# A change to a kernel

A Trainium2 kernel in raw Bass. Each change is traced through the code before it is run; then its result is given, and at the end why.

## The inputs

From the reference program:

~~~python
D_MODEL = 1024
BATCH = 1
SEQ = 512
DEPTH = 1
MIX_WIDTH = D_MODEL
HEAD_DIM = 64
NSA_HEADS = 8
NSA_KV_GROUPS = 2
HEADS_PER_GROUP = NSA_HEADS // NSA_KV_GROUPS
NSA_WIDTH = NSA_HEADS * HEAD_DIM
KV_WIDTH = NSA_KV_GROUPS * HEAD_DIM
CONV_WIDTH = MIX_WIDTH - NSA_WIDTH
CONV_GROUPS = CONV_WIDTH // HEAD_DIM
CONV_K = 3
CMP_STRIDE = 16
CMP_BLOCK = 2 * CMP_STRIDE
CMP_HIDDEN = 128
SLC_BLOCK = 64
SLC_TOPK = 8
WINDOW = 256
Q_BLOCK = 64
FORCE_BONUS = 1.0e4
N_BUCKETS = 32
MAX_DISTANCE = 128
MEM_HEADS = 4
MEM_HEAD_DIM = 64
MEM_WIDTH = MEM_HEADS * MEM_HEAD_DIM
MEM_LEN = 256
FFN_HIDDEN = -(-8 * D_MODEL // (3 * 256)) * 256
RMS_EPS = 1e-6
NEG_INF = -1e30
IN_SIZES = (NSA_WIDTH,) + (KV_WIDTH,) * 6 + (3 * NSA_HEADS,) + (CONV_WIDTH,) * 3
IN_WIDTH = sum(IN_SIZES)
IN_SPLITS = tuple(int(s) for s in np.cumsum(IN_SIZES)[:-1])
CHUNK = 64
LEFT_CHUNKS = 8
A_HEADS = 8
A_HEAD_DIM = 64
A_WIDTH = A_HEADS * A_HEAD_DIM
REL_CLIP = 128
B_HEADS = 4
B_HEAD_DIM = 128
def setup_inputs(seed=0):
    out = dict(first_inputs(seed))
    for name, value in second_inputs(seed + 1).items():
        if name != "x":
            out[name + "_2"] = value
    return out
def setup_inputs(seed=0):
    import zlib
    import numpy as np
    out = dict(_drawn_inputs(seed))
    spreads = {}
    factors = {'b_ada_2': 6.157,
     'norm1_g_2': 8.0,
     'conv_w_2': 4.907,
     'conv_b_2': 64.0,
     'b_igate_2': 64.0,
     'b_fgate_2': 5.329,
     'rel_bias_2': 8.0,
     'mlstm_norm_g_2': 22.005,
     'norm2_g_2': 8.0,
     'final_g_2': 7.875}
    for name, (base, spread) in spreads.items():
        noise = np.random.default_rng([zlib.crc32(name.encode()), seed]).standard_normal(out[name].shape)
        drawn = base * np.exp(spread * noise) if base else spread * noise
        out[name] = __import__('jax').numpy.asarray(drawn.astype(out[name].dtype))
    for name, factor in factors.items():
        out[name] = (out[name] * factor).astype(out[name].dtype)
    return out
~~~

## The kernel

This version passes the check below. Parts that the changes do not touch are left out, as marked.

~~~python
from contextlib import ExitStack
import math
import numpy as np
import concourse.bass as bass
from concourse import mybir
F32 = mybir.dt.float32
F32R = mybir.dt.float32r
U32 = mybir.dt.uint32
ALU = mybir.AluOpType
ACT = mybir.ActivationFunctionType
AX = mybir.AxisListType
P = 128
T = 512
NT = T // P
D = 1024
KD = D // P
NH, HD = 8, 64
# ... lines 18 to 59 left out
N_SMALL = small_columns()
C_ID, C_ONE, C_IOTA, C_SEL, C_TRI, C_ROW = 0, 128, 256, 384, 896, 1024
# ... lines 62 to 96 left out
    out.append(tile_k(i["w_out"][0]))
# ... lines 98 to 162 left out
def build(nc, weights, x_in, mem_in, smalls_in, consts_in, sel_in, win_in, cmp_in, band_in, out):
    ctx = ExitStack()
    with ctx:
        def sb(name, shape, dt=F32):
            return ctx.enter_context(nc.sbuf_tensor(name, shape, dt))
        def sem(name):
            return ctx.enter_context(nc.semaphore(name))
# ... lines 170 to 177 left out
        small = sb("small", [P, N_SMALL])
# ... lines 179 to 200 left out
        prob = at(0, 4, T)
        probT = at(2048, 2, T)
        least = at(3072, 96)
        total = at(3168, 96)
# ... lines 205 to 210 left out
        bias_sel = at(17472, NH, T)
        bias_win = at(21568, NH, 384)
        bias_cmp = at(24640, NH, NT, 32)
# ... lines 214 to 226 left out
        q_split = split("late_queries_split", h_base, 0, NH, 2 * P)
# ... lines 228 to 249 left out
        bias_band = at(17920, NH, T)
# ... lines 251 to 304 left out
        bank = [ctx.enter_context(nc.psum_tensor(f"bank{n}", [P, T], F32)) for n in range(6)]
# ... lines 306 to 310 left out
        ident = const[:, C_ID:C_ID + P]
        ones = const[:, C_ONE:C_ONE + P]
        iota = const[:, C_IOTA:C_IOTA + P]
        rowmask = const[:, C_ROW:C_ROW + 1]
# ... lines 315 to 320 stand in the diff
        rcol_done = sem("token_columns_done")
        rcol_ready = sem("token_columns_ready")
        ff_silu = sem("ff_silu")
# ... lines 324 to 349 left out
        dve_chain = sem("dve_chain")
# ... lines 351 to 355 left out
        logits_ready = sem("logits_ready")
        qk_done = sem("qk_done")
        prob_ready = sem("prob_ready")
        prob_turned = sem("prob_turned")
        probT_ready = sem("probT_ready")
        pv_done = sem("pv_done")
        head_out = sem("head_group_out")
        cmp_logits = sem("cmp_logits")
        cmp_shifted = sem("cmp_shifted")
        cmp_prob = sem("cmp_prob")
# ... lines 366 to 457 left out
        first, takers, bank_of, tile_of, tiles_ = {}, "", [], [], 0
# ... lines 459 to 464 left out
        assert tiles_ == KINDS.count("S")
# ... lines 466 to 500 left out
        U_WIN, U_SEL, U_MEM, U_BAND = 0, 32, 64, 80
        G_WIN, G_CMP, G_SEL, G_MEM, G_BAND, GROUPS = 0, 4, 8, 12, 16, 20
        S_BANK = (0, 1, 6, 7)
        def nsa_unit(i):
            return i // NH, (i % NH) // 2 + 4 * (i % 2)
        def win_blocks(i):
            return min(i // NH + 1, 3)
        def causal_blocks(i):
            return i // NH + 1
# ... lines 510 to 612 left out
        def _(pool):
            flat_biases = [b.rearrange("p a b -> p (a b)")[:, n:n + D] for b in (bias_win, bias_sel)
                           for n in range(0, NH * b.shape[2], D)]
# ... lines 616 to 620 left out
            def add_square(idx, k):
# ... lines 622 to 631 left out
                nc.gpsimd.tensor_tensor(sum_, before, sq[:, n % 2, :], ALU.add).then_inc(sq_summed, 1)
            half = [slice(g * HD, (g + 1) * HD) for g in range(2)]
            def attention_parts():
                pool.wait_ge(logits_ready, U_WIN + 18)
# ... lines 636 to 639 left out
                for n in range(NH):
# ... lines 641 to 647 left out
            def memory_squares():
                pool.wait_ge(mem_loaded, 16)
                nc.gpsimd.tensor_tensor(mem_acc, memT[:, 0, :], memT[:, 0, :], ALU.mult).then_inc(mem_squared, 1)
                for k in range(1, KD):
# ... lines 652 to 654 left out
                    last = nc.gpsimd.tensor_tensor(mem_acc, mem_acc, mem_sq, ALU.add)
                    last.then_inc(mem_squared if k < KD - 1 else sq_ready, 1)
            def add_chunks(n, y):
                pool.wait_ge(y_scaled, len(BY_POOL) * (n + 1))
                pool.wait_ge(rstd_for_pool, n + 1)
                for i, k in enumerate(BY_POOL):
                    nc.gpsimd.tensor_tensor(y[:, k, :], y[:, k, :], rstd[:, :], ALU.mult).then_inc(y_multiplied, 1)
                    pool.wait_ge(y_multiplied, len(BY_POOL) * n + i + 1)
                    nc.gpsimd.tensor_tensor(xT[:, k, :], xT[:, k, :], y[:, k, :], ALU.add).then_inc(y_added, 1)
            count = 0
            for n, kind in enumerate(KINDS):
                if kind != "S":
                    continue
# ... lines 668 to 671 left out
                if count == tile_of[first["w_out"]] + 2:
                    attention_parts()
# ... lines 674 to 678 left out
                for idx, name in POOLED.items():
                    for k in range(1, KD - 1):
                        if tile_of[first[name] + k] + 2 == count:
                            add_square(idx, k)
                if count == tile_of[first["ffn"] + 1] + 1:
                    add_chunks(0, yT)
                if count == tile_of[first["cv2"] + 1] + 1:
# ... lines 686 to 709 left out
        @block.scalar
        def _(act_e):
            a = nc.scalar
            def link(ins, n=[0]):
# ... lines 714 to 723 stand in the diff
                if n >= 2:
                    act_e.wait_ge(sq_summed, n - 1)
                a.activation(sq[:, n % 2, 0:free], src(k), ACT.Square).then_inc(sq_ready, 1)
            def root(idx, width, free=T):
# ... lines 728 to 730 left out
                link(a.activation(rms[:, 0:free], bank[7][:, 0:free], ACT.Ln, bias=eps[:, 0:1], scale=1.0 / width))
                if idx in ADDS:
                    a.activation(bank[6][:, :], rms[:, :], ACT.Exp, scale=-0.5).then_inc(rstd_ready, 1)
                    if idx in SHARED:
                        a.activation(rstd[:, :], rms[:, :], ACT.Exp, scale=-0.5).then_inc(rstd_for_pool, 1)
                    return
                a.activation(rstd[:, 0:free], rms[:, 0:free], ACT.Exp, scale=-0.5).then_inc(rstd_ready, 1)
# ... lines 738 to 755 left out
            def high(name, k, dst, free=T, shift=None):
                n = split_base[name] + k
                act_e.wait_ge(full_ready, full_base[name] + k + 1)
                if shift is not None:
                    a.activation(dst, whole(n)[:, 0:free], ACT.Identity, bias=shift(k)).then_inc(high_ready, 1)
                    return
                a.activation(dst, whole(n)[:, 0:free], ACT.Copy).then_inc(high_ready, 1)
            def raw_high(idx, k, gain):
                a.activation(h_split[:, 0, k, :], xT[:, k, :], ACT.Copy, scale=gain(k)).then_inc(high_ready, 1)
# ... lines 765 to 767 left out
            split_tiles = [n for n, kind in enumerate(KINDS) if kind == "S"]
            w_count = [0]
            def weight_high(j, ahead=1):
                upto = tile_of[j] + 1
                if ahead and upto < len(split_tiles) and split_tiles[upto] <= split_tiles[upto - 1] + 4:
                    upto += 1
                cast_upto(upto)
            def cast_upto(upto):
                while w_count[0] < min(upto, len(split_tiles)):
                    s = w_count[0]
                    w_count[0] += 1
                    n = split_tiles[s]
                    act_e.wait_ge(tile_loaded[n % RING], 16 * (n // RING + 1))
                    if s - 2 in last_job:
                        act_e.wait_ge(proj_done, last_job[s - 2] + 1)
                    elif s >= 2:
                        act_e.wait_ge(w_used, s - 1)
                    a.activation(w_split[:, s % 2, 0, :], ring[:, n % RING, :], ACT.Copy).then_inc(w_high, 1)
            def take(j, dst, func=ACT.Copy, scale=1.0, m=P, n=T, bias=0.0):
                weight_high(j)
                act_e.wait_ge(proj_done, j + 1)
                return a.activation(dst, bank[bank_of[j]][0:m, 0:n], func, scale=scale, bias=bias).then_inc(evac_act, 1)
            def take_whole(n, dst):
                weight_high(first[WHOLE[n]])
                act_e.wait_ge(whole_scaled, n + 1)
                a.activation(dst, bank[2][:, :], ACT.Identity, bias=whole_bias[:, n:n + 1]).then_inc(evac_act, 1)
            def exponential(u0, i, blocks, col):
                u, w = u0 + i, P * blocks(i)
                act_e.wait_ge(logits_ready, u + 1)
                a.activation(prob[:, u % 4, 0:w], prob[:, u % 4, 0:w], ACT.Exp, scale=-1.0,
                             bias=least[:, col(i):col(i) + 1],
                             accum_out=total[:, col(i):col(i) + 1]).then_inc(prob_ready, 1)
            def softmax(u0, units, blocks, col, after=None, begun=0):
                for pair in range(units // 2 + 1):
                    for half in range(2):
                        i = 2 * pair + half
                        if begun <= i < units:
                            exponential(u0, i, blocks, col)
                        i -= 2
                        if i >= 0:
                            u, w = u0 + i, P * blocks(i)
                            act_e.wait_ge(prob_turned, u + 1)
                            if u >= 2:
                                act_e.wait_ge(pv_done, u - 1)
                            a.activation(probT[:, u % 2, 0:w], bank[2 + u % 2][:, 0:w],
                                         ACT.Copy).then_inc(probT_ready, 1)
                    if after:
                        after(pair)
# ... lines 816 to 822 stand in the diff
                square(0, k, lambda k: xT[:, k, :])
                if k == 4:
                    weight_high(first["qk"] + 1, ahead=0)
            root(0, D)
            act_e.dma_start(bias_sel, sel_in.rearrange("p (a b) -> p a b", a=NH)).then_inc(bias_loaded, 16)
            act_e.dma_start(bias_win, win_in.rearrange("p (a b) -> p a b", a=NH)).then_inc(bias_loaded, 16)
            act_e.dma_start(bias_cmp, cmp_in.rearrange("p (a b c) -> p a b c", a=NH, b=NT)).then_inc(bias_loaded, 16)
            for k in range(8):
                weight_high(first["qk"] + k)
            j = first["conv"]
            for k in range(5):
                weight_high(j + k)
            act_e.wait_ge(cmp_zeroed, 1)
            for kv in range(2):
# ... lines 837 to 840 left out
                if kv == 0:
                    a.activation(hid[:, :, 0:NCMP], hidden_[:, 0:2], ACT.Gelu_apprx_tanh,
                                 bias=pe_sum[:, 0:1]).then_inc(cmp_gelu, 1)
                else:
                    a.activation(hid_four[:, :, :, 0:NCMP], hidden_[:, 0:2].unsqueeze(2).to_broadcast([P, 2, 4, NCMP]),
                                 ACT.Gelu_apprx_tanh, bias=pe_sum[:, 1:2]).then_inc(cmp_gelu, 1)
            weight_high(j + 5)
# ... lines 848 to 855 left out
            for k in range(6, 12):
                weight_high(j + k)
# ... lines 858 to 864 left out
            weight_high(j, ahead=0)
# ... lines 866 to 868 left out
            win_col = lambda i: i // NH * NH + nsa_unit(i)[1]
            for i in range(2):
                exponential(U_WIN, i, win_blocks, win_col)
            act_e.wait_ge(rcol_ready, 1)
            for t in range(NT):
                take(j + t, vtok[:, t, :], n=408, scale=rcol[:, t:t + 1])
            act_e.wait_ge(*taken(j + 3))
            a.activation(gsig, vtok[:, :, 384:408], ACT.Exp, scale=-1.0).then_inc(gates_exp, 1)
            def beside_window(pair):
                if pair == 2:
                    act_e.dma_start(memT, mem_in.rearrange("k p m -> p k m")).then_inc(mem_loaded, 16)
                    weight_high(first["w_out"])
# ... lines 881 to 887 stand in the diff
                if t >= 2:
# ... lines 889 to 894 stand in the diff
                a.activation(sq[:, 0, :], o_tok[:, t, :], ACT.Square,
                             accum_out=o_mean[:, 0, t:t + 1]).then_inc(o_square, 1)
            def beside_selected(pair):
                if pair % 3 == 0 and pair // 3 - 1 in range(4):
# ... lines 899 to 906 stand in the diff
            act_e.wait_ge(o_square, NT)
            link(a.activation(o_mean[:, 1, :], o_mean[:, 0, :], ACT.Ln, bias=eps[:, 0:1], scale=1.0 / 512))
            a.activation(o_mean[:, 1, :], o_mean[:, 1, :], ACT.Exp, scale=-0.5).then_inc(o_rms, 1)
            for c in range(4):
                act_e.wait_ge(o_turned, c + 1)
                a.activation(merged[:, 0, c, :], bank[(6, 7, 2, 3)[c]][:, :], ACT.Copy,
                             scale=sm("gn_nsa", c)).then_inc(o_high, 1)
            def memory_highs(k):
# ... lines 915 to 921 stand in the diff
            take_and_norm(3, "w_out", yT, between=memory_highs)
            for k in range(2):
                take(first["mk"] + k, mk[:, k, :], n=NM)
            weight_high(first["mv"], ahead=0)
# ... lines 926 to 932 left out
            cast_upto(tile_of[first["mq"]] + 1)
# ... lines 934 to 937 left out
            weight_high(first["mq"])
# ... lines 939 to 943 left out
            weight_high(first["mo"])
            softmax(U_MEM, 16, lambda i: 2, lambda i: i)
            highs("om", om_split)
            def scale_for_pool(idx, y, gain, k):
                if k in BY_POOL:
                    act_e.wait_ge(sq_ready, norm_base[idx] + k + 1)
                    a.activation(y[:, k, :], y[:, k, :], ACT.Copy, scale=sm(gain, k)).then_inc(y_scaled, 1)
            def after_output(k):
                scale_for_pool(5, yT, "norm3", k)
                if k == KD - 1:
                    weight_high(first["ffn"] + 1)
# ... lines 955 to 961 left out
            cast_upto(tile_of[first["ffn"] + 1] + 2)
            for m in range(KF):
                j = first["ffn"] + 2 * m
                weight_high(j)
                act_e.wait_ge(*taken(j))
                a.activation(ff_gate[:, m % 2, :], ff_gate[:, m % 2, :], ACT.Silu).then_inc(ff_silu, 1)
                weight_high(j + 1)
# ... lines 969 to 977 left out
            act_e.dma_start(bias_band, band_in.rearrange("p (a b) -> p a b", a=NH)).then_inc(band_loaded, 16)
            weight_high(first["cv2"] + 1)
            norm(8, lambda k: xT[:, k, :], D, ready=lambda k: chunk_added(7, k))
            highs(8, h_split, shift=lambda k: mod[:, k:k + 1])
            def conv2_silu(k):
                act_e.wait_ge(conv2_acc, k + 1)
                a.activation(cv2[:, k, :], conv_acc[:, k % 2, :], ACT.Silu,
                             bias=sm("conv_b2", k)).then_inc(conv2_ready, 1)
# ... lines 986 to 992 left out
            take(first["if"], row_i, ACT.Identity, m=BH, bias=sm("b_if", 0, 1, BH))
            cast_upto(tile_of[first["vb"]])
# ... lines 995 to 998 left out
            for t in range(NT):
                j = first["vb"] + t
                weight_high(j)
# ... lines 1002 to 1004 left out
            cast_upto(tile_of[first["vb"]] + 3)
            act_e.wait_ge(f_row, 1)
            link(a.activation(row_a, row_f, ACT.Abs))
            link(a.activation(row_a, row_a, ACT.Exp, scale=-1.0))
            a.activation(row_a, row_a, ACT.Ln, bias=eps[0:BH, 1:2]).then_inc(rows_ln, 1)
            for t in range(NT):
                take(first["va"] + t, va[:, t, :])
                if t == 0:
                    act_e.wait_ge(rows_m, 1)
                    a.activation(row_f, row_f, ACT.Exp, scale=-1.0).then_inc(rows_exp, 1)
# ... lines 1015 to 1020 left out
            def head_inverse(h):
                mean, inverse = den[:, 4 * h:4 * h + 4], den[:, 16 + 4 * h:20 + 4 * h]
                act_e.wait_ge(hb_sq, h + 1)
                link(a.activation(inverse, mean, ACT.Ln, bias=eps[:, 0:1], scale=1.0 / P))
                a.activation(inverse, inverse, ACT.Exp, scale=-0.5).then_inc(hb_inverse, 1)
            def decay(i):
# ... lines 1027 to 1032 left out
                last = a.activation(wdec[:, i % 2, 0:P], wdiag[:, i % 2, :], ACT.Exp, scale=-1.0, bias=b_s)
                if w > P:
                    last = a.activation(wdec[:, i % 2, P:w], mrow[h % 2][:, (s + 1) * P:T], ACT.Exp,
                                        scale=-1.0, bias=b_s)
# ... lines 1037 to 1066 left out
            for i in range(2):
                exponential(U_BAND, i, causal_blocks, lambda i: i)
            take(first["qk2"] + 7, qk2[:, 7, :])
            weight_high(first["branch"])
            softmax(U_BAND, 32, causal_blocks, lambda i: i, begun=2)
            weight_high(first["branch"] + 2, ahead=0)
            highs("ya", ya_split)
            for m in range(KD):
                j = first["branch"] + 4 * m
                for g in range(2):
                    jg = j + g
                    weight_high(jg)
# ... lines 1079 to 1083 left out
            weight_high(first["w_out2"], ahead=0)
            high("y2", KD - 1, y2_split[:, 0, KD - 1, :])
            log_exp_table()
            for k in range(KD):
                weight_high(first["w_out2"] + k)
                if k == KD - 1:
                    weight_high(first["pq"] + 1)
# ... lines 1091 to 1140 left out
            for e in range(NE):
# ... lines 1142 to 1145 left out
                if e == FIRST_SPREAD - 3:
                    act_e.wait_ge(best_ready, 1)
                    a.activation(expd, expd, ACT.Exp).then_inc(best_exp, 1)
# ... lines 1149 to 1175 left out
        def _(dve):
            v = nc.vector
            chain = [0]
            def link(ins):
                chain[0] += 1
                ins.then_inc(dve_chain, 1)
                dve.wait_ge(dve_chain, chain[0])
            v.memset(rms[:, :], 0.0).then_inc(zeroed, 1)
            v.memset(eps[:, 0:1], EPS).then_inc(dve_chain, 1)
# ... lines 1185 to 1191 stand in the diff
                make(k, whole(n)[:, 0:free]).then_inc(full_ready, 1)
            def low(name, k, dst, free=T, shift=None):
                n = split_base[name] + k
                dve.wait_ge(high_ready, n + 1)
                if shift is not None:
                    v.scalar_tensor_tensor(out=dst(1), in0=whole(n)[:, 0:free], scalar=shift(k), in1=dst(0),
                                           op0=ALU.add, op1=ALU.subtract).then_inc(low_ready, 1)
# ... lines 1199 to 1206 left out
            def norm(idx, src, dst, gain, free=T, shift=None, add=False):
# ... lines 1208 to 1214 left out
                for k in range(NORMS[idx]):
                    one = v.scalar_tensor_tensor(out=src(k) if add else dst(k), in0=src(k), scalar=gain(k),
                                                 in1=rstd[:, 0:free], op0=ALU.mult, op1=ALU.mult)
                    if add:
                        link(one)
                        v.tensor_tensor(dst(k), dst(k), src(k), ALU.add).then_inc(normed, 1)
                    else:
                        one.then_inc(normed, 1)
            def times_gain(tile_, gain, done):
                dve.wait_ge(tile_loaded[tile_ % RING], 16 * (tile_ // RING + 1))
                by_chunk = lambda w: w.rearrange("p (k m) -> p k m", k=KD)
                v.tensor_tensor(by_chunk(whole_weight), by_chunk(ring[:, tile_ % RING, :]),
                                gain.unsqueeze(2).to_broadcast([P, KD, P]), ALU.mult).then_inc(done, 1)
# ... lines 1228 to 1240 left out
            def scaled(j, dst, scale=1.0):
                dve.wait_ge(proj_done, j + 1)
                v.scalar_tensor_tensor(out=dst, in0=bank[bank_of[j]][:, :], scalar=scale, in1=rstd[:, :],
                                       op0=ALU.mult, op1=ALU.mult).then_inc(evac_dve, 1)
            def add_output(idx, y, gain, banks):
                mine = [k for k in range(KD) if not (idx in SHARED and k in BY_POOL)]
                dve.wait_ge(rstd_ready, idx + 1)
                for i, k in enumerate(mine):
# ... lines 1249 to 1253 left out
                    v.tensor_tensor(xT[:, k, :], xT[:, k, :], product_, ALU.add).then_inc(
# ... lines 1255 to 1260 left out
            def leave(group, heads, col, where, gate=None, adds=None, scaled=False):
                o = bank[4 + group % 2][:, 0:heads * HD].rearrange("p (h d) -> p h d", h=heads)
                by = rrec[:, col:col + heads]
                if not scaled:
                    link(v.reciprocal(by, total[:, col:col + heads]))
                if scaled:
                    dve.wait_ge(head_out, group)
                    by = rgate[:, col:col + heads]
                elif gate is not None:
                    by = rgate[:, col:col + heads]
                    link(v.tensor_tensor(by, rrec[:, col:col + heads], gate, ALU.mult))
                by = by.unsqueeze(2).to_broadcast([P, heads, HD])
                if adds is None:
                    v.tensor_tensor(where, o, by, ALU.mult).then_inc(head_out, 1)
                    return
                part = sq[:, 1, 0:heads * HD].rearrange("p (h d) -> p h d", h=heads)
# ... lines 1277 to 1300 stand in the diff
                    if after:
                        after(pair)
            def pair_tokens(j, kv):
                dve.wait_ge(proj_done, j + 1)
# ... lines 1305 to 1314 left out
                                  [P, 8, 16, 2])).then_inc(cmp_pe_ready, 1)
            v.memset(kcmp_diag, 0.0)
            v.memset(hid_four, 0.0)
            v.memset(vcmp_diag, 0.0).then_inc(cmp_zeroed, 1)
# ... lines 1319 to 1324 stand in the diff
                else:
                    scaled(first["qk"] + k, qk[:, k, :], QS if k < 4 else 1.0)
            dve.wait_ge(rcol_done, 1)
            v.tensor_copy(rcol[:, :], bank[7][:, 0:NT]).then_inc(rcol_ready, 1)
            for j in range(4):
# ... lines 1330 to 1336 left out
                for k in range(1, 3):
                    link(v.scalar_tensor_tensor(out=y[:, k:T], in0=cx[:, 0:T - k], scalar=sm("conv_w", 4 * k + j),
                                                in1=y[:, k:T], op0=ALU.mult, op1=ALU.add))
                v.tensor_tensor(cc, cb, y, ALU.mult).then_inc(conv_ready, 1)
            dve.wait_ge(bias_negated, NEGATED)
            def sel_bias(i):
                t, h = nsa_unit(i)
                return bias_sel[:, h, 384 - P * t:T]
            def win_bias(i):
                t, h = nsa_unit(i)
                return bias_win[:, h, max(256 - P * t, 0):384]
            def o_heads(t):
                return o_tok[:, t, :].rearrange("p (h d) -> p h d", h=NH)
            def window_out(t):
                if t == 0:
                    dve.wait_ge(gates_exp, 1)
                    link(v.tensor_scalar(gsig, gsig, 1.0, None, ALU.add))
                    link(v.reciprocal(gsig, gsig))
                    link(v.tensor_scalar(gsig[:, 0, 0:24:3], gsig[:, 0, 0:24:3], rowmask, None, ALU.mult))
                leave(G_WIN + t, NH, NH * t, o_heads(t), gate=gsig[:, t, 2:24:3])
# ... lines 1357 to 1366 left out
            def attention_parts(pair):
                if pair == 11:
                    keys_in_other_half()
# ... lines 1370 to 1390 stand in the diff
            for t in range(NT):
                dve.wait_ge(cmp_valued, t + 1)
                leave(G_CMP + t, NH, 64 + NH * t, o_heads(t), adds=G_WIN + t, scaled=True)
            def selected_out(t):
                leave(G_SEL + t, NH, 32 + NH * t, o_heads(t), gate=gsig[:, t, 1:24:3], adds=G_CMP + t)
# ... lines 1396 to 1398 left out
            def split_conv(pair):
                k, step = divmod(pair - 2, 3)
                if pair == 2:
                    dve.wait_ge(rstd_ready, 2)
                if k in range(4) and step == 0:
# ... lines 1404 to 1410 stand in the diff
                v.tensor_scalar(o_tok[:, t, :], o_tok[:, t, :], o_mean[:, 1, t:t + 1], None,
                                ALU.mult).then_inc(o_normed, 1)
            for c in range(4):
# ... lines 1414 to 1421 left out
            attend(U_MEM, 16, MH, lambda i: 2, None, lambda i: i,
# ... lines 1423 to 1433 left out
            def ada_tile(c):
# ... lines 1435 to 1443 left out
                else:
                    dve.wait_ge(ada_used, c)
                    ins = v.scalar_tensor_tensor(out=sums, in0=w, scalar=condT[:, c % KD:c % KD + 1], in1=sums,
                                                 op0=ALU.mult, op1=ALU.add)
# ... lines 1448 to 1465 left out
            v.tensor_tensor(mod[:, :], bank[6][:, 0:48], sm("b_ada", 0, 48), ALU.add).then_inc(mod_ready, 1)
            dve.wait_ge(mod_ready, 1)
            link(v.scalar_tensor_tensor(out=gmod[:, 0:8], in0=mod[:, 8:16], scalar=1.0, in1=sm("norm1_2", 0, 8),
                                        op0=ALU.add, op1=ALU.mult))
            link(v.scalar_tensor_tensor(out=gmod[:, 8:16], in0=mod[:, 32:40], scalar=1.0, in1=sm("norm2_2", 0, 8),
                                        op0=ALU.add, op1=ALU.mult))
# ... lines 1472 to 1480 left out
            for k in range(8):
# ... lines 1482 to 1487 left out
                for d in range(1, 4):
                    one = v.scalar_tensor_tensor(out=y[:, d:T], in0=u[:, 0:T - d],
                                                 scalar=sm("conv_w2", 8 * (3 - d) + k), in1=y[:, d:T],
                                                 op0=ALU.mult, op1=ALU.add)
# ... lines 1492 to 1497 left out
            v.tensor_scalar(row_f, row_f, sm("b_if", 1, 1, BH), None, ALU.add).then_inc(f_row, 1)
# ... lines 1499 to 1501 left out
            link(v.tensor_tensor_scan(row_a, row_b, row_f, 0.0, ALU.add, ALU.add))
            link(v.tensor_tensor(row_b, row_i, row_a, ALU.subtract))
            link(v.tensor_tensor_scan(row_i, row_b, row_b, 0.0, ALU.max, ALU.max))
            v.tensor_tensor(row_f, row_a, row_i, ALU.add).then_inc(rows_m, 1)
            dve.wait_ge(cols_out, 1)
            scale = P ** -0.5
            dve.wait_ge(conv2_ready, 8)
            def head_square(h):
# ... lines 1510 to 1512 left out
                v.tensor_reduce(den[:, 4 * h:4 * h + 4], head_sq, AX.X, ALU.add).then_inc(hb_sq, 1)
# ... lines 1514 to 1518 left out
            for i in range(BH * NT + 1):
                if i < BH * NT:
# ... lines 1521 to 1525 left out
                    v.tensor_tensor(wdiag[:, i % 2, :], mrow[h % 2][:, s * P:(s + 1) * P],
                                    const[:, C_TRI:C_TRI + P], ALU.add).then_inc(diag_ready, 1)
# ... lines 1528 to 1585 left out
            for k in range(8):
                j = first["w_out2"] + k
                dve.wait_ge(proj_done, j + 1)
                v.scalar_tensor_tensor(out=xT[:, k, :], in0=bank[bank_of[j]][:, :], scalar=mod[:, 16 + k:17 + k],
                                       in1=xT[:, k, :], op0=ALU.mult, op1=ALU.add).then_inc(evac_dve, 1)
# ... lines 1591 to 1720 left out
            def axpy(j):
# ... lines 1722 to 1728 left out
                v.scalar_tensor_tensor(out=wide[:, :], in0=rows_, scalar=coef[:, j:j + 1], in1=wide[:, :],
                                       op0=ALU.mult, op1=ALU.add).then_inc(gather_used, 1)
# ... lines 1731 to 1765 left out
            for k in range(KD):
                dve.wait_ge(peer_turned, k + 1)
                v.scalar_tensor_tensor(out=xT[:, k, :], in0=bank[2 + k % 2][:, :], scalar=mod[:, 40 + k:41 + k],
                                       in1=xT[:, k, :], op0=ALU.mult, op1=ALU.add).then_inc(x3_ready, 1)
# ... lines 1770 to 1772 left out
        def _(pe):
# ... lines 1774 to 1800 left out
            def keep_busy(count, b=5):
                for n in range(count):
                    mm(bank[b][:, :], ones, const[:, 0:T], start=True, stop=True)
# ... lines 1804 to 1873 left out
            def token_major(x, n, tiles=NT, per=2, before=None):
                width = D // per
                j = job[0]
                job[0] += tiles
                for q in range(KD // per):
# ... lines 1879 to 1881 left out
                    for t in range(tiles):
                        if q == 0:
                            bank_free(j + t)
                        for c in range(per):
                            k = q * per + c
# ... lines 1887 to 1893 left out
            def score(u, w, q, k, last=True):
                if u >= 4:
                    pe.wait_ge(logits_ready, u - 3)
                ins = mm(bank[S_BANK[u % 4]][:, 0:w], q, k, start=True, stop=last)
                if last:
                    ins.then_inc(qk_done, 1)
            def score_rest(u, w, q, k):
                mm(bank[S_BANK[u % 4]][:, 0:w], q, k, start=False, stop=True).then_inc(qk_done, 1)
            def attend(u0, g0, units, per, q, k, blocks, head, vals, before_turn=None, begun=0, busy=(0, 0),
                       after_turn=None, rest=lambda i: None):
                def scores(pair):
                    both = [i for i in (2 * pair, 2 * pair + 1) if i >= begun]
                    for i in both:
                        score(u0 + i, P * blocks(i), q(i), k(i), last=rest(i) is None)
                    for i in both:
                        if rest(i):
                            score_rest(u0 + i, P * blocks(i), *rest(i))
                def turn_prob(i):
                    u = u0 + i
                    pe.wait_ge(prob_ready, u + 1)
                    if u >= 2:
                        pe.wait_ge(probT_ready, u - 1)
                    for c in range(blocks(i)):
                        last = nc.tensor.transpose(bank[2 + u % 2][:, c * P:(c + 1) * P],
                                                   prob[:, u % 4, c * P:(c + 1) * P], ident)
                    last.then_inc(prob_turned, 1)
                def values(i):
                    u, g, h = u0 + i, g0 + i // per, head(i)
                    pe.wait_ge(probT_ready, u + 1)
                    if i % per == 0 and g >= 2:
                        pe.wait_ge(head_out, g - 1)
                    for c in range(blocks(i)):
                        last = mm(bank[4 + g % 2][:, h * HD:(h + 1) * HD], probT[:, u % 2, c * P:(c + 1) * P],
                                  vals(i, c), start=(c == 0), stop=(c == blocks(i) - 1))
                    last.then_inc(pv_done, 1)
                for pair in range(units // 2 + 2):
                    if pair == 1 and after_turn:
                        before_turn()
                        turn_prob(0)
                        turn_prob(1)
                        keep_busy(1)
                        after_turn()
                    if pair < units // 2:
                        scores(pair)
                    if pair == 1 and before_turn and not after_turn:
                        before_turn()
                    for half in range(2):
                        if pair >= 2:
                            values(2 * (pair - 2) + half)
                        if (2 if after_turn else 1) <= pair <= units // 2:
                            turn_prob(2 * (pair - 1) + half)
                    if pair < 2:
                        keep_busy(busy[pair], (3, 5)[pair])
            def turn_chosen(t):
                pe.wait_ge(chosen_ready, t + 1)
                for n in range(3):
                    last = nc.tensor.transpose(bank[2 + t][:, n * P:(n + 1) * P],
                                               chosen[:, 1 + t, n * P:(n + 1) * P], ident)
                last.then_inc(chosen_turned, 1)
            def turn(count, src, free, base):
                for c in range(count):
                    if c >= 2:
                        pe.wait_ge(free, base + c - 1)
                    for t in range(NT):
                        last = nc.tensor.transpose(bank[2 + c % 2][:, t * P:(t + 1) * P],
# ... lines 1959 to 1969 stand in the diff
                return ready
            dense(1, h_split, ready=split_and_sum(0))
            square_sum(0, KD - 1)
# ... lines 1973 to 1975 left out
            for t in range(NT):
                last = mm(bank[7][:, t:t + 1], rstd[:, t * P:(t + 1) * P], ident[:, 0:1], start=True, stop=True)
# ... lines 1978 to 2001 left out
            def nsa_head(i):
                return nsa_unit(i)[1]
            def nsa_q(i):
                t, h = nsa_unit(i)
                g = h // 4
                return qk[g * HD:(g + 1) * HD, h % 4, t * P:(t + 1) * P]
            def nsa_k(i, branch, lo):
                t, h = nsa_unit(i)
                g = h // 4
                return qk[g * HD:(g + 1) * HD, 6 + branch, lo * P:(t + 1) * P]
            def selected_q(i):
                t, h = nsa_unit(i)
                return q_split[:, h, (t - 2) * P:(t - 1) * P] if t >= 2 else nsa_q(i)
            def selected_k(i):
                t, h = nsa_unit(i)
                if t < 2:
                    return nsa_k(i, 0, 0)
                if i == 2 * NH:
                    pe.wait_ge(q_low, NH)
                    pe.wait_ge(k_copied, 2)
                    pe.wait_ge(k_lowered, 2)
                return k_twice[:, h // 4, 0:(t + 1) * P]
            def selected_rest(i):
                t, h = nsa_unit(i)
# ... lines 2026 to 2028 left out
            def nsa_v(i, branch, c):
                g = nsa_unit(i)[1] // 4
                a0 = 256 * branch + g * HD
                return vtok[:, c, a0:a0 + HD]
            def first_near(i):
                return max(i // NH - 2, 0)
            def sum_conv(q):
                if q == 3:
                    pe.wait_ge(*taken(first["conv"] + 11))
                    for i in range(2):
                        score(U_WIN + i, P * win_blocks(i), nsa_q(i), nsa_k(i, 1, first_near(i)))
# ... lines 2040 to 2045 left out
            token_major(h_split, 408, before=sum_conv)
            pe.wait_ge(rstd_ready, 2)
            attend(U_WIN, G_WIN, 32, NH, nsa_q, lambda i: nsa_k(i, 1, first_near(i)), win_blocks, nsa_head,
                   lambda i, c: nsa_v(i, 1, first_near(i) + c),
# ... lines 2050 to 2081 stand in the diff
                        if c == 0:
                            pe.wait_ge(o_normed, t + 1)
                        if c == 1:
                            pe.wait_ge(rstd_ready, 3)
                        last = nc.tensor.transpose(bank[(6, 7, 2, 3)[c]][:, t * P:(t + 1) * P],
                                                   o_tok[:, t, c * P:(c + 1) * P], ident)
# ... lines 2088 to 2091 left out
            pe.wait_ge(logits_ready, U_MEM)
# ... lines 2093 to 2119 left out
            token_major(m_split, NM, tiles=2, per=4)
# ... lines 2121 to 2125 left out
            attend(U_MEM, G_MEM, 16, MH,
                   lambda i: mq[(i % 2) * HD:(i % 2 + 1) * HD, (i % MH) // 2, (i // MH) * P:(i // MH + 1) * P],
                   lambda i: mk[(i % 2) * HD:(i % 2 + 1) * HD, (i % MH) // 2, :], lambda i: 2,
                   lambda i: i % MH, lambda i, c: mv[:, c, (i % MH) * HD:(i % MH + 1) * HD], busy=(2, 2))
# ... lines 2130 to 2140 left out
            keep_busy(3)
# ... lines 2142 to 2274 left out
            attend(U_BAND, G_BAND, 32, NH, band_q, band_k, causal_blocks, lambda i: i % NH,
                   lambda i, c: va[:, c, (i % NH) * HD:(i % NH + 1) * HD],
                   before_turn=lambda: pe.wait_ge(full_ready, full_base["yb"] + 4), begun=2, busy=(0, 1),
# ... lines 2278 to 2408 left out
~~~

## The check

Each version is built for the chip and then run in the instruction-level simulator with its race detector on. The run must end, and the outputs must be finite and agree with the reference within bounds. A version can fail by a data race, a semaphore race, a deadlock, NaN or inf, wrong values, a read of memory that it has not written, or a refusal by the build. The simulator fills memory that was never written with NaN and refuses most reads of bytes that still belong to an earlier tile. The race detector takes semaphore waits and drains, with what follows from them, as order. Queue order serves between TensorE's matmuls and transposes, except in the row-tile case below; on another engine it does not order a compute instruction's write after an earlier compute instruction's read, whatever the distance. It also counts as data races, when nothing orders them, two engines on one PSUM bank and 32-partition quadrant, reads included; two matmuls from different row tiles of one tiling mode into one bank and quadrant; and two Pool instructions in which different Q7 cores both read or both write the same 16 partitions, the cores being counted from each operand's start partition. A wait on an engine's compute instruction covers its earlier compute instructions. Most reads of SBUF or PSUM bytes last written under another tensor's name are refused, padding included.

## Change 1, to the kernel above

~~~diff
--- before.py
+++ after.py
@@ -315,6 +315,7 @@
         def sm(name, k=0, n=1, rows=P):
             a = SMALL[name][0] + k
             return small[0:rows, a:a + n]
+        smalls_in_sem = sem("small_vectors_loaded")
         consts_in_sem = sem("consts_loaded")
         zeroed = sem("rms_zeroed_at_first")
         x_loaded = [sem(f"x_loaded{k}") for k in range(KD)]
@@ -714,10 +715,10 @@
                 n[0] += 1
                 ins.then_inc(act_chain, 1)
                 act_e.wait_ge(act_chain, n[0])
-            act_e.dma_start(small[:, :], smalls_in).then_inc(consts_in_sem, 16)
+            act_e.dma_start(small[:, :], smalls_in).then_inc(smalls_in_sem, 16)
             for k in range(0, KD, 2):
                 act_e.dma_start(xT[:, k, :], x_in[k]).then_inc(x_loaded[k], 16)
-                if k == 0:
+                if k == 2:
                     act_e.dma_start(const[:, :], consts_in).then_inc(consts_in_sem, 16)
             def square(idx, k, src, free=T):
                 n = norm_base[idx] + k
@@ -816,7 +817,7 @@
             log_exp_table()
             weight_high(first["qk"], ahead=0)
             act_e.wait_ge(eps_set, 1)
-            act_e.wait_ge(consts_in_sem, 32)
+            act_e.wait_ge(smalls_in_sem, 16)
             for k in range(KD):
                 act_e.wait_ge(x_loaded[k], 16)
                 raw_high(0, k, lambda k: sm("norm0", k))
@@ -881,7 +882,8 @@
             softmax(U_WIN, 32, win_blocks, win_col, after=beside_window, begun=2)
             for t in range(NT):
                 act_e.wait_ge(cmp_shifted, t + 1)
-                a.activation(prob[:, t, 0:256], prob[:, t, 0:256], ACT.Exp, scale=-1.0).then_inc(cmp_prob, 1)
+                a.activation(prob[:, t, 256:512], prob[:, t, 256:512], ACT.Exp, scale=-1.0).then_inc(cmp_prob, 1)
+            sel_col = lambda i: 32 + i // NH * NH + nsa_unit(i)[1]
             for t in range(NT):
                 act_e.wait_ge(cmp_turned, 1 + t)
                 act_e.wait_ge(pv_done, U_SEL)
@@ -889,6 +891,9 @@
                     act_e.wait_ge(cmp_valued, t - 1)
                 a.activation(probT[:, t % 2, 0:256], bank[2 + t % 2][:, 0:256],
                              ACT.Copy).then_inc(cmp_turned_out, 1)
+                if t in (1, 2):
+                    exponential(U_SEL, 2 * t - 2, causal_blocks, sel_col)
+                    exponential(U_SEL, 2 * t - 1, causal_blocks, sel_col)
             def square_rows(t):
                 act_e.wait_ge(head_out, G_SEL + t + 1)
                 wait(act_e, o_square, t)
@@ -899,8 +904,7 @@
                     high(1, pair // 3 - 1, conv_split[:, pair // 3 - 1, 1, :])
                 if pair % 4 == 0 and pair >= 8:
                     square_rows(pair // 4 - 2)
-            softmax(U_SEL, 32, causal_blocks, lambda i: 32 + i // NH * NH + nsa_unit(i)[1],
-                    after=beside_selected)
+            softmax(U_SEL, 32, causal_blocks, sel_col, begun=4, after=beside_selected)
             root(2, D, NM)
             for t in range(3, NT):
                 square_rows(t)
@@ -915,7 +919,7 @@
                 if k == KD - 1:
                     weight_high(first["mk"] + 1, ahead=0)
                 if k < 2:
-                    weight_high(first["w_out"] + k + 1)
+                    cast_upto(tile_of[first["w_out"]] + 4)
                     for c in range(4 * k, 4 * k + 4):
                         high(2, c, m_split[:, 0, c, :], NM)
             cast_upto(tile_of[first["w_out"]] + 3)
@@ -1185,7 +1189,7 @@
             chain[0] += 1
             dve.wait_ge(dve_chain, 1)
             v.memset(eps[:, 1:2], 1.0).then_inc(eps_set, 1)
-            dve.wait_ge(consts_in_sem, 32)
+            dve.wait_ge(smalls_in_sem, 16)
             def value(name, k, make, free=T):
                 n = split_base[name] + k
                 wait(dve, low_ready, n - 1)
@@ -1277,24 +1281,25 @@
                 link(v.tensor_tensor(part, o, by, ALU.mult))
                 dve.wait_ge(head_out, adds + 1)
                 v.tensor_tensor(where, where, part, ALU.add).then_inc(head_out, 1)
-            def attend(u0, units, per, blocks, bias, col, done, after=None):
+            def logits(u0, i, blocks, bias, col):
+                u, w = u0 + i, P * blocks(i)
+                dve.wait_ge(qk_done, u + 1)
+                if u >= 4:
+                    dve.wait_ge(prob_turned, u - 3)
+                x, s = prob[:, u % 4, 0:w], bank[S_BANK[u % 4]][:, 0:w]
+                if bias is None:
+                    v.tensor_scalar(x, s, 0.0, 3.0e38, ALU.add, ALU.min,
+                                    accum_out=least[:, col(i):col(i) + 1]).then_inc(logits_ready, 1)
+                else:
+                    v.tensor_tensor_reduce(x, s, bias(i), 1.0, 3.0e38, ALU.add, ALU.min,
+                                           least[:, col(i):col(i) + 1]).then_inc(logits_ready, 1)
+            def attend(u0, units, per, blocks, bias, col, done, after=None, begun=0, last=None):
                 for pair in range(units // 2 + 3):
                     for i in (2 * pair, 2 * pair + 1):
-                        if i >= units:
-                            continue
-                        u, w = u0 + i, P * blocks(i)
-                        dve.wait_ge(qk_done, u + 1)
-                        if u >= 4:
-                            dve.wait_ge(prob_turned, u - 3)
-                        x, s = prob[:, u % 4, 0:w], bank[S_BANK[u % 4]][:, 0:w]
-                        if bias is None:
-                            v.tensor_scalar(x, s, 0.0, 3.0e38, ALU.add, ALU.min,
-                                            accum_out=least[:, col(i):col(i) + 1]).then_inc(logits_ready, 1)
-                        else:
-                            v.tensor_tensor_reduce(x, s, bias(i), 1.0, 3.0e38, ALU.add, ALU.min,
-                                                   least[:, col(i):col(i) + 1]).then_inc(logits_ready, 1)
+                        if begun <= i < units:
+                            logits(u0, i, blocks, bias, col)
                     behind = 2 * (pair - 2)
-                    if behind > 0 and behind % per == 0:
+                    if behind > 0 and behind % per == 0 and (last is None or behind <= last):
                         n = behind // per - 1
                         dve.wait_ge(pv_done, u0 + (n + 1) * per)
                         done(n)
@@ -1319,6 +1324,7 @@
             for k in range(KD):
                 raw_low(0, k, lambda k: sm("norm0", k))
             late_rstd(0)
+            dve.wait_ge(consts_in_sem, 16)
             for k in range(8):
                 if k in (4, 5):
                     pair_tokens(first["qk"] + k, k - 4)
@@ -1370,21 +1376,27 @@
                 if 12 <= pair < 16:
                     query_low(2 * pair - 24)
                     query_low(2 * pair - 23)
+            sel_col = lambda i: 32 + i // NH * NH + nsa_unit(i)[1]
             attend(U_WIN, 32, NH, win_blocks, win_bias, lambda i: i // NH * NH + nsa_unit(i)[1], window_out,
-                   after=attention_parts)
+                   after=attention_parts, last=3 * NH)
+            dve.wait_ge(prob_turned, U_SEL)
             for t in range(NT):
                 dve.wait_ge(cmp_logits, t + 1)
-                x = prob[:, t, 0:256].rearrange("p (h n) -> p h n", h=NH)
+                x = prob[:, t, 256:512].rearrange("p (h n) -> p h n", h=NH)
                 low_ = least[:, 64 + NH * t:64 + NH * t + NH]
-                link(v.tensor_tensor(x, bank[S_BANK[t]][:, 0:256].rearrange("p (h n) -> p h n", h=NH),
+                link(v.tensor_tensor(x, bank[S_BANK[t]][:, 256:512].rearrange("p (h n) -> p h n", h=NH),
                                      bias_cmp[:, :, t, :], ALU.add))
                 link(v.tensor_reduce(low_, x, AX.X, ALU.min))
                 v.tensor_tensor(x, x, low_.unsqueeze(2).to_broadcast([P, NH, 32]),
                                 ALU.subtract).then_inc(cmp_shifted, 1)
-            for t in range(NT):
-                dve.wait_ge(cmp_prob, t + 1)
-                link(v.tensor_reduce(total[:, 64 + NH * t:64 + NH * t + NH],
-                                     prob[:, t, 0:256].rearrange("p (h n) -> p h n", h=NH), AX.X, ALU.add))
+            dve.wait_ge(pv_done, U_SEL)
+            window_out(NT - 1)
+            for i in range(4):
+                logits(U_SEL, i, causal_blocks, sel_bias, sel_col)
+            for t in (0, 2):
+                dve.wait_ge(cmp_prob, t + 2)
+                link(v.tensor_reduce(total[:, 64 + NH * t:64 + NH * t + 2 * NH].rearrange("p (t h) -> p t h", t=2),
+                                     prob[:, t:t + 2, 256:512].rearrange("p t (h n) -> p t h n", h=NH), AX.X, ALU.add))
             link(v.reciprocal(rrec[:, 64:96], total[:, 64:96]))
             link(v.tensor_tensor(rgate[:, 64:96].rearrange("p (t h) -> p t h", t=NT),
                                  rrec[:, 64:96].rearrange("p (t h) -> p t h", t=NT), gsig[:, :, 0:24:3], ALU.mult))
@@ -1404,7 +1416,7 @@
                     value(1, k, conv_value)
                 if k in range(4) and step == 2:
                     low(1, k, lambda part: conv_split[:, k, 1 + part, :])
-            attend(U_SEL, 32, NH, causal_blocks, sel_bias, lambda i: 32 + i // NH * NH + nsa_unit(i)[1], selected_out,
+            attend(U_SEL, 32, NH, causal_blocks, sel_bias, sel_col, selected_out, begun=4,
                    after=split_conv)
             dve.wait_ge(o_rms, 1)
             for t in range(NT):
@@ -1959,11 +1971,13 @@
                                                    src[:, t, c * P:(c + 1) * P], ident)
                     last.then_inc(turned, 1)
             pe.wait_ge(zeroed, 1)
-            for n in range(8):
+            for n in range(6):
                 mm(bank[5][:, :], rms[:, 0:P], rms[:, :], start=True, stop=True)
-            pe.wait_ge(consts_in_sem, 32)
             def split_and_sum(idx):
                 def ready(k):
+                    if k == 1:
+                        pe.wait_ge(smalls_in_sem, 16)
+                        pe.wait_ge(consts_in_sem, 16)
                     if k:
                         square_sum(idx, k - 1)
                     pe.wait_ge(low_ready, split_base[idx] + k + 1)
@@ -2050,32 +2064,37 @@
                    before_turn=lambda: pe.wait_ge(*taken(first["vtok"] + 3)), begun=2, busy=(0, 2))
             pe.wait_ge(logits_ready, U_SEL)
             for t in range(NT):
-                by_group = bank[S_BANK[t]][:, 0:256].rearrange("p (g h n) -> p h g n", g=2, h=4)
+                by_group = bank[S_BANK[t]][:, 256:512].rearrange("p (g h n) -> p h g n", g=2, h=4)
                 for h in range(4):
                     last = mm(by_group[:, h], qk[:, h, t * P:(t + 1) * P], kcmp_diag, start=True, stop=True)
                 last.then_inc(cmp_logits, 1)
+            for i in range(4):
+                score(U_SEL + i, P * causal_blocks(i), selected_q(i), selected_k(i))
             def cmp_values(t):
                 pe.wait_ge(cmp_turned_out, 1 + t)
+                if t >= 2:
+                    pe.wait_ge(logits_ready, U_SEL + 1)
+                    keep_busy(4 - t, 0)
                 pe.wait_ge(head_out, G_CMP + t - 1)
                 for g in range(2):
                     last = mm(bank[4 + t % 2][:, g * 256:(g + 1) * 256], probT[:, t % 2, g * P:(g + 1) * P],
                               vcmp_diag[:, g].rearrange("p a b -> p (a b)"), start=True, stop=True)
                 last.then_inc(cmp_valued, 1)
             pe.wait_ge(probT_ready, U_SEL)
-            keep_busy(4, 3)
+            keep_busy(3, 3)
             for t in range(NT):
                 pe.wait_ge(cmp_prob, t + 1)
                 if t >= 2:
                     pe.wait_ge(cmp_turned_out, t - 1)
                 for g in range(2):
-                    last = nc.tensor.transpose(bank[2 + t % 2][:, g * P:(g + 1) * P], prob[:, t, g * P:(g + 1) * P], ident)
+                    last = nc.tensor.transpose(bank[2 + t % 2][:, g * P:(g + 1) * P], prob[:, t, 256 + g * P:256 + (g + 1) * P], ident)
                 last.then_inc(cmp_turned, 1)
                 if t:
                     cmp_values(t - 1)
             cmp_values(NT - 1)
             pe.wait_ge(cmp_shifted, NT)
             attend(U_SEL, G_SEL, 32, NH, selected_q, selected_k, causal_blocks, nsa_head,
-                   lambda i, c: nsa_v(i, 0, c), busy=(4, 0), rest=selected_rest)
+                   lambda i, c: nsa_v(i, 0, c), begun=4, rest=selected_rest)
             def turn_merged():
                 for c in range(4):
                     for t in range(NT):
~~~

### Trace

1. Hunks in order.
- New semaphore `smalls_in_sem`; `small` loads on it, `const` alone on `consts_in_sem`, issued after x chunk 2.
- ACT: start wait becomes `smalls_in_sem` 16.
- ACT: compressed exp moves to `prob[:, t, 256:512]`; `exponential(U_SEL, 0..3)` issued inside the probT copy loop at t=1,2; `softmax(U_SEL, begun=4)`.
- ACT: `memory_highs` casts up to `tile_of[w_out]+4`.
- DVE: start wait on `smalls_in_sem`; `logits` split out; `attend` gains `begun`, `last`; `consts_in_sem` 16 after `late_rstd(0)`.
- DVE: window attend with `last=24`; wait `prob_turned` 32; compressed work on columns 256:512 of prob and S banks; `window_out(3)` later; logits of units 32..35 early; sums by pairs of t.
- PE: 6 warm-ups; const waits inside `ready(1)`; compressed scores to columns 256:512; scores 32..35 early; `keep_busy(4 - t, 0)` in `cmp_values`; `attend(U_SEL, begun=4)` without `busy`.

2. Start semaphores. Each now carries one DMA and is waited at 16, so no count is ambiguous. PE first reads `ones` in `square_sum(idx, k - 1)`, reached at k=1 after both waits; the warm-ups read `rms` only. DVE waits for `const` before its qk loop. ACT reads `small` after its wait. The body of `dense` is left out. The printed lines close this.

3. Early scores on PE. Units 32..35 have t=0, `causal_blocks`=1, w=128, banks `S_BANK[u % 4]` = 0, 1, 6, 7, columns 0:128. The order on PE is: 4 matmuls into bank 0 [256:512], increment `cmp_logits`=1; the same for bank 1 (=2), bank 6 (=3), bank 7 (=4); then score 32 into bank 0, 33 into bank 1, 34 into bank 6, 35 into bank 7. The waits inside `score` are `logits_ready` u-3 = 29, 30, 31, 32. All are already met by `pe.wait_ge(logits_ready, U_SEL)` (32) ahead of the block. PE therefore waits on nothing between the compressed matmuls and the four scores.

4. DVE reads of those banks. For t=0: `dve.wait_ge(prob_turned, U_SEL)`, then `dve.wait_ge(cmp_logits, 1)`, then `tensor_tensor(x, bank[0][:, 256:512], ...)`. Is this read ordered against score 32, which writes bank 0 [0:128]?
- Read after write: `cmp_logits`=1 covers PE instructions up to the fourth compressed matmul; score 32 is later. `prob_turned`=32 comes from `turn_prob(31)` in the window attend, earlier still. The wait on `qk_done` 33 comes only in `logits(U_SEL, 0)`, after the whole t loop. DVE's earlier waits in `attend` reach `pv_done` 24 and `qk_done` 32. None covers score 32.
- Write after read: PE would need `cmp_shifted` ≥ 1 before score 32. The only `pe.wait_ge(cmp_shifted, NT)` sits after `cmp_values(NT - 1)`, far later. `logits_ready` 32 is incremented by DVE before this loop.
Neither direction is ordered. In the old code the selected scores came after that `cmp_shifted` wait; moving them forward took them out from under it.

5. Do disjoint columns excuse it? Both accesses cover 128 partitions: the score output is `bank[..][:, 0:w]` with q of 128 columns, and DVE reads all partitions. The check counts two engines on one PSUM bank and quadrant as a race. The Trainium skill, "PSUM — Partial Sum Buffer", states that a different address in the same bank and quadrant still collides and that guarding goes by bank and quadrant. The same holds for t=1 (bank 1, score 33), t=2 (bank 6, score 34) and t=3 (bank 7, score 35: `cmp_logits`=4 stops before it). Four unordered PE-write and DVE-read pairs exist, on every schedule. The data itself survives `start=True`, since only bits are cleared, so the fault is the conflict and not the values.

6. A second PE suspicion: row tiles. Units 32..35 map by `nsa_unit` to h = 0, 4, 1, 5, so g = 0, 1, 0, 1, with K=64 operands at partition 0 or 64, each into its own bank. The compressed matmuls use `qk[:, h, ...]` on 128 partitions, a different tiling mode. The check's row-tile rule needs one tiling mode, so it is not met here.

7. prob halves. DVE writes `prob[:, t, 256:512]` after `prob_turned` 32, which covers the transposes of units 28..31 (w=384, columns 0:384). Logits 32..35 write columns 0:128 after `prob_turned` 29..32. ACT's compressed exp and PE's transposes use 256:512, disjoint in SBUF. Units 36..39 are still t=0, w=128; units 40..47 have w=256; unit 48 (w=384) reaches 256:384 after `prob_turned` 45, whose transposes follow the compressed ones in PE order. Closed by `dve.wait_ge(prob_turned, u - 3)`.

8. `keep_busy(4 - t, 0)` writes bank 0 whole at t=2,3. It follows `pe.wait_ge(logits_ready, U_SEL + 1)`=33, the DVE read of score 32, which also covers DVE's earlier compressed read of bank 0. Score 36 comes later on PE. Ordered.

9. Group 3 of the window. With `last=24`, `done` runs for behind = 8, 16, 24 (n=0,1,2); behind=32 is skipped and `window_out(3)` follows `pv_done` 32, giving `head_out`=4. `cmp_values(0)` writes bank 4 after `head_out` 3; `cmp_values(1)` writes bank 5 after `head_out` 4, the read of group 3. The order of `head_out` increments is unchanged.

10. Deadlock check. DVE: shifts t=0..3, `window_out(3)`, logits 32..35 (need `qk_done` 33..36, issued without blocking), sums needing `cmp_prob` 2 and 4 (ACT needs only `cmp_shifted`), then `leave(G_CMP + t)`. ACT at t=1 needs `logits_ready` 33, 34; at t=2, `cmp_valued` 1 and 35, 36. PE `cmp_values(2)` needs `head_out` 5, from `leave(G_CMP)` after `cmp_valued` 1. No cycle. `prob_ready` counts 33..36 in unit order, and softmax resumes at i=4. In PE's attend, pair 1 turns units 32, 33 into banks 2, 3 with `probT_ready` 31, 32; bank 3 was last read by ACT's t=3 copy, covered by `cmp_turned_out` 4 in `cmp_values(3)`.

11. Paired sums: `total[:, 64:80]` and `[80:96]` as [P,2,8], source [P,2,8,32]; shapes agree, and `cmp_prob` t+2 covers both tiles. `cast_upto(tile + 4)` at k=0 casts s = tile+3, waiting on `proj_done` of tile+1's last job; `take_and_norm` and `last_job` are left out, so this is not decided, and it lies later in the run.

12. Weighing. The bank conflict of steps 4 and 5 rests on printed lines, is independent of timing, and is met at the start of the compressed branch, before the undecided cast in step 11. The start-up changes before it close on printed waits. The forecast is a data race: score 32 writing bank 0 against DVE's read of `bank[0][:, 256:512]`.

Verdict before the run: it fails with a data race (chance of passing: 5 in 100).

### Result

The version failed with a data race.

~~~text
PsumBankConflict: PSUM bank conflict (core 0): PE WRITE(bank0) and the earlier DVE READ(bank0) both use PSUM bank 0, partitions 0-31, and nothing orders them: the earlier instruction is DVE instruction #150 and engine PE is only synchronized with DVE instructions through #147.
Prior Instruction I-7787 : DVE TensorTensor wait:S[cmp_logits]>=1 out=[dt.float32@arena_set+256:[[28400, 128], [1, 256]]] in=[dt.float32@bank0_set+256:[[512, 128], [1, 256]], dt.float32@arena_set+24640:[[28400, 128], [128, 8], [1, 32]]] op=AluOpType.add  update:S[dve_chain]++1
Current Instruction I-12778 :  PE Matmult wait:S[logits_ready]>=29 out=[dt.float32@bank0_set:[[512, 128], [1, 128]]] in=[dt.float32@arena_set+6592:[[28400, 64], [1, 128]], dt.float32@arena_set+3520:[[28400, 64], [1, 128]]] start_tensor_calc=True stop_tensor_calc=True tile_size=(64, 128) tile_position=(0, 0)  update:S[qk_done]++1
~~~

## Trying a fix

Step 4 found it: PE's I-12778 is score 32, DVE's I-7787 the compressed read of bank0, and cmp_shifted 1 is missing between them. Scores 33 to 35 repeat it. Each needs its own count; one wait on NT would hold score 32 longer than its bank requires.

~~~diff
--- before.py
+++ after.py
@@ -2070,4 +2070,5 @@
                 last.then_inc(cmp_logits, 1)
             for i in range(4):
+                pe.wait_ge(cmp_shifted, i + 1)
                 score(U_SEL + i, P * causal_blocks(i), selected_q(i), selected_k(i))
             def cmp_values(t):
~~~

DVE increments cmp_shifted i+1 after its linked read of bank S_BANK[i], so each early score now follows the read of its own bank. All four cmp_logits increments precede the new waits, and the shifts need no early score, so no cycle arises. The order of qk_done is unchanged. What remains is a fault behind this one: the left-out start-up lines, or the w_out cast raised to tile + 4. The pass is likelier. Chance of passing: 80 in 100.

The patched version passed the check.

The run confirms that the four per-score waits clear the race without a deadlock; the patched version was not run on a chip. It is a cure. Score `i` now waits for the subtract of tile `i`, which comes later than the bank read, and `keep_busy(3, 3)` stands behind all four waits. The scores with their waits could also follow that call. No run tested the other hunks alone.

## Why change 1 failed

Two engines that use one PSUM bank and 32-partition quadrant with nothing to order them conflict even on disjoint columns. The rule comes from the check and from the Trainium skill, "PSUM — Partial Sum Buffer". Before the change the selected scores stood behind `pe.wait_ge(cmp_shifted, NT)`.

That page reports error status 1004 and mostly wrong data for the colliding reader on trn2, so a chip would be harmed whenever the two overlap (not run).

The trace in hindsight. The forecast was right, and steps 4 and 5 decided it. The end of step 5, that the fault is "the conflict and not the values", is wrong for a chip: the stored columns survive the matmul, but a read that collides with it mostly returns wrong values. Step 2 rested partly on the left-out body of `dense`, and step 11 left `cast_upto(tile_of[first["w_out"]] + 4)` undecided for lack of `take_and_norm` and `last_job`. The patched version keeps both changes, so the check accepts them. The pairs on banks 1, 6 and 7 from step 5 are not in the message (not run alone); the patch's waits for counts 2, 3 and 4 cover them.

To carry over. When a matmul is moved earlier into unused columns of a PSUM bank that another engine still reads, find the wait it used to stand behind and check that a semaphore still orders it against that read; separate columns of one bank and quadrant give no protection.
